# Filler matmuls on the tensor engine at the stage hand-overs and before the differential-attention output transposes

A Trainium2 kernel in raw Bass, reviewed for correctness before it was run.

## The reference

~~~python
import math
import jax, jax.numpy as jnp
from jax import lax
import numpy as np
D_MODEL = 1024
BATCH = 1
SEQ = 512
DEPTH = 2
DEC_BATCH = 1
DEC_SEQ = 32
PAST_LEN = 512
CHUNK = 64
BAND_CHUNKS = 8
WINDOW_A = BAND_CHUNKS * CHUNK
HA = 8
DHA = 64
HB = 4
DHB = 64
HC = 4
DHC = 128
N_MEM = 256
REL_CLIP = 128
D_FF = 2816
QBLOCK = 128
D_MIX = HA * DHA + HB * 2 * DHB
D_IN = 3 * HA * DHA + 3 * HB * 2 * DHB
EPS = 1e-6
NEG_INF = -1e30
kernel_name = 'streaming_hybrid_band_diff_encoder'
def rmsnorm(x, g):
    xf = x.astype(jnp.float32)
    y = xf * lax.rsqrt(jnp.mean(xf * xf, axis=-1, keepdims=True) + EPS)
    return (y * g.astype(jnp.float32)).astype(x.dtype)
def swiglu(x, w_gu, w_dn):
    gate, up = jnp.split(x @ w_gu, 2, axis=-1)
    return (jax.nn.silu(gate) * up) @ w_dn
def ffn_half(x, g_pre, g_post, w_gu, w_dn):
    return x + 0.5 * rmsnorm(swiglu(rmsnorm(x, g_pre), w_gu, w_dn), g_post)
def alibi_slopes():
    return jnp.asarray(2.0 ** (-8.0 * np.arange(1, HB + 1) / HB), dtype=jnp.float32)
def rel_bias_lookup(table, rel):
    idx = jnp.clip(rel, -REL_CLIP, REL_CLIP) + REL_CLIP
    return table[:, idx].astype(jnp.float32)
def band_attention_prompt(q, k, v, rel_table):
    B, T = q.shape[:2]
    nc = T // CHUNK
    band = (BAND_CHUNKS + 1) * CHUNK
    qc = q.reshape(B, nc, CHUNK, HA, DHA)
    pad = ((0, 0), (WINDOW_A, 0), (0, 0), (0, 0))
    kp = jnp.pad(k, pad).reshape(B, nc + BAND_CHUNKS, CHUNK, HA, DHA)
    vp = jnp.pad(v, pad).reshape(B, nc + BAND_CHUNKS, CHUNK, HA, DHA)
    kb = jnp.concatenate([kp[:, o:o + nc] for o in range(BAND_CHUNKS + 1)], axis=2)
    vb = jnp.concatenate([vp[:, o:o + nc] for o in range(BAND_CHUNKS + 1)], axis=2)
    i = jnp.arange(CHUNK)
    j = jnp.arange(band)
    bias = rel_bias_lookup(rel_table, i[:, None] - (j[None, :] - WINDOW_A))
    k_pos = (jnp.arange(nc)[:, None] - BAND_CHUNKS) * CHUNK + j[None, :]
    s = jnp.einsum('bcqhd,bckhd->bchqk', qc, kb).astype(jnp.float32) * DHA ** -0.5 + bias
    s = jnp.where((k_pos >= 0)[None, :, None, None, :], s, NEG_INF)
    p = jax.nn.softmax(s, axis=-1)
    o = jnp.einsum('bchqk,bckhd->bcqhd', p.astype(vb.dtype), vb)
    return o.reshape(B, T, HA, DHA)
def band_attention_sample(q, k, v, cache_k, cache_v, past_len, rel_table):
    W = cache_k.shape[1]
    S = q.shape[1]
    k_all = jnp.concatenate([cache_k, k], axis=1)
    v_all = jnp.concatenate([cache_v, v], axis=1)
    q_pos = past_len + jnp.arange(S)
    k_pos = past_len - W + jnp.arange(W + S)
    bias = rel_bias_lookup(rel_table, q_pos[:, None] - k_pos[None, :])
    s = jnp.einsum('bqhd,bkhd->bhqk', q, k_all).astype(jnp.float32) * DHA ** -0.5 + bias
    p = jax.nn.softmax(s, axis=-1)
    return jnp.einsum('bhqk,bkhd->bqhd', p.astype(v_all.dtype), v_all)
def diff_attention(q, k, v, q_pos, k_pos, lam):
    B, Tq = q.shape[:2]
    qb = min(QBLOCK, Tq)
    nb = Tq // qb
    q_blocks = jnp.moveaxis(q.reshape(B, nb, qb, HB, 2, DHB), 1, 0)
    pos_blocks = q_pos.reshape(nb, qb)
    k_chunk = k_pos // CHUNK
    slopes = alibi_slopes()
    def attend_block(args):
        qblk, qp = args
        s = jnp.einsum('bqhid,bkhid->bihqk', qblk, k).astype(jnp.float32) * DHB ** -0.5
        dist = jnp.abs(qp[:, None] - k_pos[None, :]).astype(jnp.float32)
        s = s - slopes[:, None, None] * dist
        visible = k_chunk[None, :] <= (qp // CHUNK)[:, None]
        s = jnp.where(visible, s, NEG_INF)
        p = jax.nn.softmax(s, axis=-1)
        a = p[:, 0] - lam * p[:, 1]
        return jnp.einsum('bhqk,bkhe->bqhe', a.astype(v.dtype), v)
    o = lax.map(attend_block, (q_blocks, pos_blocks))
    return jnp.moveaxis(o, 0, 1).reshape(B, Tq, HB, 2 * DHB)
def cross_attend(q, mem_k, mem_v):
    s = jnp.einsum('bthd,bmhd->bhtm', q, mem_k).astype(jnp.float32) * DHC ** -0.5
    p = jax.nn.softmax(s, axis=-1)
    return jnp.einsum('bhtm,bmhd->bthd', p.astype(mem_v.dtype), mem_v)
def memory_kv(mem, g, w_ckv):
    B = mem.shape[0]
    mk, mv = jnp.split(rmsnorm(mem, g) @ w_ckv, 2, axis=-1)
    return mk.reshape(B, N_MEM, HC, DHC), mv.reshape(B, N_MEM, HC, DHC)
def trunk_layer(l, x, mem_k, mem_v, cache, norm_g, w_ffn_gu, w_ffn_dn, w_in, rel_bias,
                diff_lambda, subln_g, w_out, w_cq, w_co):
    g = norm_g[l]
    x = ffn_half(x, g[0], g[1], w_ffn_gu[l, 0], w_ffn_dn[l, 0])
    u = rmsnorm(x, g[2])
    B, T = u.shape[:2]
    qa, ka, va, qb, kb, vb = jnp.split(u @ w_in[l], 6, axis=-1)
    qa = qa.reshape(B, T, HA, DHA)
    ka = ka.reshape(B, T, HA, DHA)
    va = va.reshape(B, T, HA, DHA)
    qb = qb.reshape(B, T, HB, 2, DHB)
    kb = kb.reshape(B, T, HB, 2, DHB)
    vb = vb.reshape(B, T, HB, 2 * DHB)
    lam_init = 0.8 - 0.6 * math.exp(-0.3 * l)
    lp = diff_lambda[l].astype(jnp.float32)
    lam = jnp.exp(jnp.sum(lp[0] * lp[1])) - jnp.exp(jnp.sum(lp[2] * lp[3])) + lam_init
    if cache is None:
        oa = band_attention_prompt(qa, ka, va, rel_bias[l])
        pos = jnp.arange(T)
        ob = diff_attention(qb, kb, vb, pos, pos, lam)
        keep = min(WINDOW_A, T)
        new_state = (ka[:, T - keep:], va[:, T - keep:], kb, vb)
    else:
        ca_k, ca_v, cb_k, cb_v = cache
        past_len = cb_k.shape[1]
        oa = band_attention_sample(qa, ka, va, ca_k, ca_v, past_len, rel_bias[l])
        kb_all = jnp.concatenate([cb_k, kb], axis=1)
        vb_all = jnp.concatenate([cb_v, vb], axis=1)
        ob = diff_attention(qb, kb_all, vb_all, past_len + jnp.arange(T), jnp.arange(past_len + T), lam)
        new_state = (ka, va, kb, vb)
    ob = rmsnorm(ob, subln_g[l]) * (1.0 - lam_init)
    mix = jnp.concatenate([oa.reshape(B, T, HA * DHA), ob.reshape(B, T, HB * 2 * DHB)], axis=-1) @ w_out[l]
    x = x + rmsnorm(mix, g[3])
    qc = (rmsnorm(x, g[4]) @ w_cq[l]).reshape(B, T, HC, DHC)
    oc = cross_attend(qc, mem_k, mem_v).reshape(B, T, HC * DHC) @ w_co[l]
    x = x + rmsnorm(oc, g[5])
    x = ffn_half(x, g[6], g[7], w_ffn_gu[l, 1], w_ffn_dn[l, 1])
    return x, new_state
def setup_inputs(seed: int = 0) -> dict:
    key = jax.random.key(seed)
    ks = jax.random.split(key, 21)
    def nrm(k, shape, scale):
        return jax.random.normal(k, shape, jnp.float32) * scale
    wa = min(WINDOW_A, PAST_LEN)
    return {
        'x_prompt': nrm(ks[0], (BATCH, SEQ, D_MODEL), 1.0),
        'x_sample': nrm(ks[1], (DEC_BATCH, DEC_SEQ, D_MODEL), 1.0),
        'mem_prompt': nrm(ks[2], (BATCH, N_MEM, D_MODEL), 1.0),
        'cache_a_k': nrm(ks[3], (DEPTH, DEC_BATCH, wa, HA, DHA), 1.0),
        'cache_a_v': nrm(ks[4], (DEPTH, DEC_BATCH, wa, HA, DHA), 1.0),
        'cache_b_k': nrm(ks[5], (DEPTH, DEC_BATCH, PAST_LEN, HB, 2, DHB), 1.0),
        'cache_b_v': nrm(ks[6], (DEPTH, DEC_BATCH, PAST_LEN, HB, 2 * DHB), 1.0),
        'cache_mem_k': nrm(ks[7], (DEPTH, DEC_BATCH, N_MEM, HC, DHC), 1.0),
        'cache_mem_v': nrm(ks[8], (DEPTH, DEC_BATCH, N_MEM, HC, DHC), 1.0),
        'norm_g': 1.0 + nrm(ks[9], (DEPTH, 8, D_MODEL), 0.05),
        'w_ffn_gu': nrm(ks[10], (DEPTH, 2, D_MODEL, 2 * D_FF), D_MODEL ** -0.5),
        'w_ffn_dn': nrm(ks[11], (DEPTH, 2, D_FF, D_MODEL), D_FF ** -0.5),
        'w_in': nrm(ks[12], (DEPTH, D_MODEL, D_IN), D_MODEL ** -0.5),
        'rel_bias': nrm(ks[13], (DEPTH, HA, 2 * REL_CLIP + 1), 0.1),
        'diff_lambda': nrm(ks[14], (DEPTH, 4, DHB), 0.1),
        'subln_g': 1.0 + nrm(ks[15], (DEPTH, 2 * DHB), 0.05),
        'w_out': nrm(ks[16], (DEPTH, D_MIX, D_MODEL), D_MIX ** -0.5),
        'mem_norm_g': 1.0 + nrm(ks[17], (DEPTH, D_MODEL), 0.05),
        'w_cq': nrm(ks[18], (DEPTH, D_MODEL, HC * DHC), D_MODEL ** -0.5),
        'w_ckv': nrm(ks[19], (DEPTH, D_MODEL, 2 * HC * DHC), D_MODEL ** -0.5),
        'w_co': nrm(ks[20], (DEPTH, HC * DHC, D_MODEL), (HC * DHC) ** -0.5),
    }
def reference(x_prompt, x_sample, mem_prompt, cache_a_k, cache_a_v, cache_b_k, cache_b_v,
              cache_mem_k, cache_mem_v, norm_g, w_ffn_gu, w_ffn_dn, w_in, rel_bias, diff_lambda,
              subln_g, w_out, mem_norm_g, w_cq, w_ckv, w_co):
    xp = x_prompt
    xs = x_sample
    p_ak, p_av, p_bk, p_bv, p_mk, p_mv = [], [], [], [], [], []
    s_ak, s_av, s_bk, s_bv = [], [], [], []
    for l in range(DEPTH):
        mk, mv = memory_kv(mem_prompt, mem_norm_g[l], w_ckv[l])
        xp, st_p = trunk_layer(l, xp, mk, mv, None, norm_g, w_ffn_gu, w_ffn_dn, w_in, rel_bias,
                               diff_lambda, subln_g, w_out, w_cq, w_co)
        xs, st_s = trunk_layer(l, xs, cache_mem_k[l], cache_mem_v[l],
                               (cache_a_k[l], cache_a_v[l], cache_b_k[l], cache_b_v[l]),
                               norm_g, w_ffn_gu, w_ffn_dn, w_in, rel_bias,
                               diff_lambda, subln_g, w_out, w_cq, w_co)
        p_ak.append(st_p[0]); p_av.append(st_p[1]); p_bk.append(st_p[2]); p_bv.append(st_p[3])
        p_mk.append(mk); p_mv.append(mv)
        s_ak.append(st_s[0]); s_av.append(st_s[1]); s_bk.append(st_s[2]); s_bv.append(st_s[3])
    return (xp, xs,
            jnp.stack(p_ak), jnp.stack(p_av), jnp.stack(p_bk), jnp.stack(p_bv),
            jnp.stack(p_mk), jnp.stack(p_mv),
            jnp.stack(s_ak), jnp.stack(s_av), jnp.stack(s_bk), jnp.stack(s_bv))
_drawn_inputs = setup_inputs
def setup_inputs(seed=0):
    import zlib
    import numpy as np
    out = dict(_drawn_inputs(seed))
    spreads = {}
    factors = {'rel_bias': 5.054}
    for name, (base, spread) in spreads.items():
        noise = np.random.default_rng([zlib.crc32(name.encode()), seed]).standard_normal(out[name].shape)
        drawn = base * np.exp(spread * noise) if base else spread * noise
        out[name] = __import__('jax').numpy.asarray(drawn.astype(out[name].dtype))
    for name, factor in factors.items():
        out[name] = (out[name] * factor).astype(out[name].dtype)
    return out
~~~

## The kernel before

This version passed the check below.

Parts that the change does not touch are left out, as marked.

~~~python
import math
import numpy as np
import concourse.bass as bass
import concourse.mybir as mybir
F32 = mybir.dt.float32
F32R = mybir.dt.float32r
ACT = mybir.ActivationFunctionType
ALU = mybir.AluOpType
AX = mybir.AxisListType
DEPTH, D, DFF = 2, 1024, 2816
SEQ, SAMPLE, NMEM, PAST = 512, 32, 256, 512
T = SEQ + SAMPLE
H = T // 2
KD = D // 128
KF = DFF // 128
NT = SEQ // 128
TABW = 640
EPS = 1e-6
MASKED = -1e30
SLOPES = [2.0 ** (-8.0 * (h + 1) / 4) for h in range(4)]
LAM_INIT = [0.8 - 0.6 * math.exp(-0.3 * n) for n in range(DEPTH)]
GU, DN, IN, OUT, CKV, CQ, CO = 22, 8, 12, 4, 4, 2, 2
AT_IN = GU + DN
AT_OUT = AT_IN + IN
AT_CKV = AT_OUT + OUT
AT_CQ = AT_CKV + CKV
AT_CO = AT_CQ + CQ
AT_FFN = [0, AT_CO + CO]
PAIRS = AT_FFN[1] + GU + DN
DNB = KF // 2
GROUPS = (0, 128, 144)
R_BANK = 6
FFN_PIECES = [(m, None) for m in range(7)] + [(7, 0), (7, 1)]
OUT_PIECES = [(m, None) for m in range(8)]
CO_PIECES = [(m, None) for m in range(4)] + [(m, 0) for m in range(4, 8)] + [(m, 1) for m in range(4, 8)]
PIECES = (FFN_PIECES, OUT_PIECES, CO_PIECES, FFN_PIECES)
Y_AT = [sum(len(p) for p in PIECES[:n]) for n in range(5)]
S_AT = [sum(len(p) - 1 for p in PIECES[:n]) for n in range(5)]
# ... lines 39 to 52 left out
def schedule():
# ... lines 54 to 64 left out
    def run(units, caches, outs_after):
        turn_at = [t + 2 for t in range(len(units))]
        steps = []
        for t in range(turn_at[-1] + 3):
# ... lines 69 to 72 left out
            if t < len(units):
# ... lines 74 to 77 left out
                for m in range(2 if u["kind"] == "B" else 1):
# ... lines 79 to 82 left out
                    n_probs[u["kind"]] += 1
                    s["before"] = probs_owner.get(s["place"])
                    probs_owner[s["place"]] = u
                    if u["kind"] != "C":
# ... lines 87 to 120 left out
OWN, CROSS, TOTAL, OWN_COUNT, SLOT_USERS, UNITS = schedule()
def build(nc, x_prompt, x_sample, mem_prompt, cache_a_k, cache_a_v, cache_b_k, cache_b_v,
# ... lines 123 to 148 left out
    inv_x = place("inv_x", [128, 6])
    ident = place("ident", [128, 128])
    ones = place("ones", [128, 128])
    eps = place("eps", [128, 1])
# ... lines 153 to 213 left out
    SQ = (sq_gu, sq_in, sq_cq, sq_gu)
# ... lines 215 to 225 left out
    psum = nc.alloc_psum_tensor("psum", [128, 8, 512], F32)
    flat = psum[:, :, :].rearrange("p b n -> p (b n)")
    rev_dram = nc.dram_tensor("bias_rev_dram", [16, 768], F32, kind="Internal").ap()
    tab_dram = nc.dram_tensor("bias_tab_dram", [16, 128, TABW], F32, kind="Internal").ap()
    def sem(name):
        return nc.alloc_semaphore(name)
# ... lines 232 to 277 left out
    def banks(b, n=H):
        return psum[:, b:b + 2, 0:n]
    def slot_ap(slot, rows, n, start=0):
        return flat[0:rows, slot * 1024 + start:slot * 1024 + start + n]
# ... lines 282 to 301 left out
    CQ_BANK = (0, 2, 4, 2)
# ... lines 303 to 311 left out
    def _(sp):
# ... lines 313 to 350 left out
        for s in range(2):
            load(0, s, w_gu_v[0][:, :, s * DFF:s * DFF + 128], first=True)
        for l in range(DEPTH):
            base = l * PAIRS
# ... lines 355 to 383 left out
            pair(base + AT_OUT, w_out_v[l], 3)
            tiles(base + AT_CKV, w_ckv_v[l], CKV)
            tiles(base + AT_CQ, w_cq_v[l], CQ)
            with sp.Fori(0, CO) as j:
                for s in range(2):
                    load(base + AT_CO + j, s, w_co_v[l][:, :, bass.ds(j * 512 + s * 256, 256)])
            ffn(l, 1)
            if l + 1 < DEPTH:
                for s in range(2):
                    load(base + PAIRS, s, w_gu_v[(l + 1) * 2][:, :, s * DFF:s * DFF + 128])
    @block.gpsimd
    def _(pool):
        pool.memset(ident[:, :], 0.0).then_inc(iden, 1)
        pool.memset(ones[:, :], 1.0).then_inc(consts, 1)
        pool.memset(eps[:, :], EPS).then_inc(consts, 1)
        pool.wait_ge(iden, 1)
        pool.affine_select(out=ident[:, :], in_=ident[:, :], compare_op=ALU.not_equal, fill=1.0,
                           base=0, pattern=[[-1, 128]], channel_multiplier=1).then_inc(iden, 1)
        pool.dma_start(gains_nat[0:16, :], norm_g.rearrange("l i d -> (l i) d")).then_inc(setup_loaded, 16)
        pool.dma_start(gains_nat[16:18, :], mem_norm_g).then_inc(setup_loaded, 16)
        pool.dma_start(sub_nat[:, :], subln_g).then_inc(setup_loaded, 16)
        pool.dma_start(lam_in[:, :, :, :].rearrange("p l a d -> p (l a d)"),
                       diff_lambda.rearrange("(o l) a d -> o (l a d)", o=1).broadcast_to([128, DEPTH * 4 * 64])
                       ).then_inc(setup_loaded, 16)
        pool.dma_start(bias_in[:, :], rel_bias.rearrange("l h n -> (l h) n")).then_inc(setup_loaded, 16)
        pool.iota(dist[:, :], [[-1, TABW]], base=PAST, channel_multiplier=1,
                  allow_small_or_imprecise_dtypes=True).then_inc(dist_ready, 1)
        pool.memset(q_pad[:, :, :, :], 0.0).then_inc(consts, 1)
        pool.memset(masktile[:, :], MASKED).then_inc(consts, 1)
        pool.wait_ge(rev_ready, 2)
        pool.dma_start(rev_dram[:, 0:767], bias_rev[:, :]).then_inc(rev_stored, 16)
        pool.wait_ge(rev_stored, 16)
        pool.dma_start(tab_dram, bass.AP(rev_dram.tensor, 127, [[768, 16], [-1, 128], [1, TABW]])
                       ).then_inc(tab_made, 16)
        pool.wait_ge(tab_made, 16)
        pool.wait_ge(consts, 4)
        pool.dma_start(tab_dram[:, 0:64, 576:640].rearrange("t p w -> p t w"),
                       masktile[:, :].rearrange("p (t w) -> p t w", t=1).broadcast_to([64, 16, 64])
                       ).then_inc(tab_masked, 16)
        def store_keys(l, g, prompt, sample):
            pool.wait_ge(nat_kept, l * 32 + g * 16 + 8)
            settled(pool)
            pool.dma_start(prompt[l].rearrange("(i p) n -> p i n", p=128), k_nat[:, 0:NT, :]).then_inc(k_stored, 16)
            settled(pool)
            pool.dma_start(sample[l], k_nat[0:SAMPLE, NT, :]).then_inc(k_stored, 16)
        def store_values(l, g, prompt, sample):
            pool.wait_ge(nat_kept, l * 32 + g * 16 + 16)
            settled(pool)
            pool.dma_start(prompt[l].rearrange("(i p) n -> p i n", p=128),
                           v_nat[:, 0:NT, g * 512:(g + 1) * 512]).then_inc(v_stored, 16)
            settled(pool)
            pool.dma_start(sample[l], v_nat[0:SAMPLE, NT, g * 512:(g + 1) * 512]).then_inc(v_stored, 16)
        def pad_query(l, it):
            u, (side, place_) = it["of"], it["pad"]
            part = slice(64 * side, 64 * side + 64)
            tile = u["h"] // 2 if u["kind"] == "A" else 8 + u["h"]
            rows = rows_of(u["i"])
            if it["pad_free"] is not None:
                pool.wait_ge(slot_ready, l * TOTAL["slot"] + it["pad_free"] + 1)
                settled(pool)
            pool.tensor_copy(q_pad[part, side, place_, 0:rows], qk[part, tile, u["i"] * 128:u["i"] * 128 + rows]
                             ).then_inc(q_padded, 1)
        k_outs = [(fl(p_a_k), fl(s_a_k)), (fl2(p_b_k), fl2(s_b_k))]
        v_outs = [(fl(p_a_v), fl(s_a_v)), (fl(p_b_v), fl(s_b_v))]
        for l in range(DEPTH):
            store_keys(l, 0, *k_outs[0])
            store_values(l, 0, *v_outs[0])
            store_keys(l, 1, *k_outs[1])
            pool.wait_ge(qk_kept, l * 16 + 16)
            settled(pool)
            for it in SLOT_USERS:
                if "pad" in it:
                    pad_query(l, it)
                    if it["biased"] == 5:
                        store_values(l, 1, *v_outs[1])
            pool.wait_ge(kv_nat, l * 8 + 4)
            settled(pool)
            pool.dma_start(fl(p_mem_k)[l].rearrange("(k p) n -> p k n", p=128), mk_nat[:, :, :]).then_inc(mem_stored, 16)
            pool.wait_ge(kv_nat, l * 8 + 8)
            settled(pool)
            pool.dma_start(fl(p_mem_v)[l].rearrange("(k p) n -> p k n", p=128), mv_nat[:, :, :]).then_inc(mem_stored, 16)
            pool.wait_ge(mem_stored, l * 32 + 32)
        pool.wait_ge(k_stored, 64 * DEPTH)
        pool.wait_ge(v_stored, 64 * DEPTH)
        pool.wait_ge(mem_stored, 32 * DEPTH)
    @block.tensor
    def _(pe):
        def turn(out, src):
            rows = src.shape[0]
            return pe.transpose(out, src, ident[0:rows, 0:rows])
        def chunk(pair, slot, bank, inputs, blocks, first, last, count=None):
            pe.wait_ge(w_lo_ready, 2 * pair + slot + 1)
            for b, k in enumerate(blocks):
                if count:
                    count(k)
                product(slot, b, bank, inputs(k), first and b == 0, last and b == len(blocks) - 1)
            return pe_last[0]
        pe_last = [None]
        def product(slot, b, bank, xs, start, stop, half=None):
            hi, lo = xs
            wh = w_hi[:, slot, b * 128:(b + 1) * 128]
            wl = w_lo[:, slot, b * 128:(b + 1) * 128]
            n = hi.shape[-1]
            halves = [(0, H), (H, T)] if n == T else [(0, n)]
            for w, xx, s0, s1 in ((wh, hi, start, False), (wh, lo, False, False), (wl, hi, False, stop)):
                for part, (c0, c1) in enumerate(halves):
                    if half in (None, part):
                        pe_last[0] = pe.matmul(psum[:, bank + part, 0:c1 - c0], w, xx[:, c0:c1], start=s0, stop=s1)
        def half_chunk(pair, slot, bank, inputs, blocks, half, first, last, before=None):
            pe.wait_ge(w_lo_ready, 2 * pair + slot + 1)
            for b, k in enumerate(blocks):
                if before:
                    before(k)
                product(slot, b, bank, inputs(k), first and b == 0, last and b == len(blocks) - 1, half)
            return pe_last[0]
        def token_sums(sums, half, bank, col):
            for i, start in enumerate(GROUPS):
                t = half * H + start
                mm = pe.matmul(psum[:, bank, col + i:col + i + 1], sums[:, t:t + 128], ones[:, 0:1], start=True, stop=True)
            return mm
        def spread(cols, col, bank):
            for i in range(2):
                turn(psum[:, bank, i * 128:(i + 1) * 128], cols[:, col + i:col + i + 1].broadcast_to([128, 128]))
            return pe.matmul(psum[:, bank, 256:H], cols[:, col + 2:col + 3].broadcast_to([128, 128]),
                             ident[:, 112:128], start=True, stop=True)
        def norm_y(l, st, half):
            p = len(PIECES[st]) - 1 if half or st == 1 else piece_of(st, 7, 0)
            pe.wait_ge(y_summed, s_count(l, st, p))
            token_sums(sumsq, half, 4 + half, 0).then_inc(y_norm, 1)
        def spread_y(l, st, half):
            pe.wait_ge(y_inverse, 8 * l + 2 * st + half + 1)
            pe.wait_ge(y_ready, y_count(l, st, len(PIECES[st]) - 1 if half else piece_of(st, 7, None if st == 1 else 0)))
            spread(inv_y, 3 * half, R_BANK + half).then_inc(y_spread, 1)
        def norm_x(q, bank):
            pe.wait_ge(x_summed, 6 * q + 6)
            token_sums(sumx, 0, bank, 0)
            token_sums(sumx, 1, bank, 3).then_inc(x_norm, 1)
        def spread_x(q, half, bank):
            pe.wait_ge(x_inverse, q + 1)
            spread(inv_x, 3 * half, bank).then_inc(x_spread, 1)
        def first_chunks(pair, q, before=None, between=None):
            def arrived(half):
                def wait(k):
                    pe.wait_ge(u_lo_ready, 16 * q + 8 * half + k + 1)
                    if before and half == 0 and k == 4:
                        before()
                return wait
            half_chunk(pair, 0, 0, u_in, range(KD), 0, True, True, arrived(0))
            if between:
                between()
            half_chunk(pair, 1, 2, u_in, range(KD), 0, True, True)
            half_chunk(pair, 0, 0, u_in, range(KD), 1, True, True, arrived(1)).then_inc(chunk_done, 1)
            half_chunk(pair, 1, 2, u_in, range(KD), 1, True, True).then_inc(chunk_done, 1)
        def u_in(k):
            return u_hi[:, k, :], u_lo[:, k, :]
        def h_in(k):
            return h_hi[:, k, :], h_lo[:, k, :]
        def ffn(l, f):
            q = 4 * l + 3 * f
            n = 2 * l + f
            st = 3 * f
            base = l * PAIRS + AT_FFN[f]
            def tile(pair, bank, local):
                for s in range(2):
                    pe.wait_ge((gate_scaled, up_scaled)[s], n * KF + local - 1)
                    chunk(pair, s, bank + 2 * s, u_in, range(KD), True, True).then_inc(chunk_done, 1)
            late_norms(base, q)
            chunk(base + 1, 0, 4, u_in, range(KD), True, True).then_inc(chunk_done, 1)
            norm_x(q, 7)
            def early(k):
                if k == 4:
                    spread_x(q, 0, 7)
            half_chunk(base + 1, 1, 6, u_in, range(KD), 0, True, True, early)
            pe.wait_ge(r_pre_kept, 2 * q + 1)
            spread_x(q, 1, 7)
            pe.wait_ge(r_pre_kept, 2 * q + 2)
            half_chunk(base + 1, 1, 6, u_in, range(KD), 1, True, True).then_inc(chunk_done, 1)
            with pe.Fori(1, GU // 2) as j:
                tile(base + 2 * j, 0, 2 * j)
                tile(base + 2 * j + 1, 4, 2 * j + 1)
            pe.wait_ge(h_lo_ready, (n + 1) * KF - 1)
            for m in range(2):
                down(l, st, n, base + GU + m, m, m)
            with pe.Fori(1, 3) as j:
                for m in range(2):
                    down(l, st, n, base + GU + 2 * j + m, m, 2 * j + m)
            down(l, st, n, base + GU + 6, 0, 6)
            pair = base + GU + 7
            pe.wait_ge(y_ready, y_count(l, st, 5))
            half_chunk(pair, 0, 2, h_in, range(DNB), 0, True, False)
            half_chunk(pair, 1, 2, h_in, range(DNB, KF), 0, False, True).then_inc(half_done, 1)
            half_chunk(pair, 0, 2, h_in, range(DNB), 1, True, False).then_inc(chunk_done, 1)
            norm_y(l, st, 0)
            def early(k):
                if k == DNB + 5:
                    spread_y(l, st, 0)
            half_chunk(pair, 1, 2, h_in, range(DNB, KF), 1, False, True, early).then_inc(chunk_done, 1)
        def late_norms(pair, q):
            l, st = divmod(q - 1, 4)
            if q:
                first_chunks(pair, q, lambda: norm_y(l, st, 1), lambda: spread_y(l, st, 1))
            else:
                first_chunks(pair, q)
        def down(l, st, n, pair, parity, m):
            if not (isinstance(m, int) and m < 2):
                pe.wait_ge(y_ready, l * Y_AT[4] + Y_AT[st] + m - 1)
            chunk(pair, 0, 2 * parity, h_in, range(DNB), True, False).then_inc(chunk_done, 1)
            pe.wait_ge(h_lo_ready, (n + 1) * KF)
            chunk(pair, 1, 2 * parity, h_in, range(DNB, KF), False, True).then_inc(chunk_done, 1)
        def attention(l, steps):
            for step in steps:
                for it in step["uses"]:
                    slot = it["slot"] % 2
                    if it["slot"] >= 2:
                        pe.wait_ge(*slot_free(it["slot"] - 2, l))
                    if it["use"] == "cache":
                        tile, width = it["tile"], 128
                        if it["of_kind"] == "C":
                            pe.wait_ge(cmk_loaded, l * 16 + 16)
                            src = cmk_nat[:, tile, :]
                        else:
                            pe.wait_ge(kc_loaded[tile % 2], l * 64 + 32 * (it["of_kind"] == "B") + 16 * (tile // 2 + 1))
                            src = kc_nat[:, tile % 2, :]
                        for m in range(4):
                            mm = turn(slot_ap(slot, 128, 128, m * 128), src[:, m * 128:(m + 1) * 128])
                    elif it["use"] == "out":
                        if it["tile"] >= 4:
                            pe.wait_ge(head_normed, l * 8 + 2 * (it["tile"] - 3))
                        elif it["slot"] < OWN_COUNT["slot"]:
                            pe.wait_ge(o_kept, l * TOTAL["unit"] + 2 * (NT + 1) * (it["tile"] + 1))
                        else:
                            pe.wait_ge(o_kept, l * TOTAL["unit"] + OWN_COUNT["unit"] + (NT + 1) * (it["tile"] + 1))
                        for i in range(NT + 1):
                            mm = turn(slot_ap(slot, 128, rows_of(i), i * 128),
                                      o_nat[0:rows_of(i), it["tile"] % 4, i, :])
                    else:
                        mm = score(l, it, slot)
                    mm.then_inc(slot_ready, 1)
                for u in step["turn"]:
                    ub, rows = u["unit"] % 2, rows_of(u["i"])
                    if u["kind"] == "B":
                        pe.wait_ge(combined, l * TOTAL["combined"] + u["combined"] + 1)
                    else:
                        pe.wait_ge(expd, l * TOTAL["expd"] + u["scores"][0]["expd"] + 1)
                    if u["unit"] == 0:
                        pe.wait_ge(nat_kept, l * 32 + 32)
                    if u["unit"] >= 2:
                        pe.wait_ge(turned_kept, l * TOTAL["turned"] + UNITS[u["unit"] - 2]["turned"])
                    settled(pe)
                    p = probs_at(u["scores"][0])
                    n = keys_of(u)
                    for k in range((n + 127) // 128):
                        keys = min(128, n - k * 128)
                        mm = turn(psum[0:keys, 4 + ub, k * rows:(k + 1) * rows], p[0:rows, k * 128:k * 128 + keys])
                    mm.then_inc(turned, 1)
                for u in step["value"]:
                    ub, rows, h = u["unit"] % 2, rows_of(u["i"]), u["h"]
                    pe.wait_ge(turned_kept, l * TOTAL["turned"] + u["turned"])
                    if u["unit"] >= 2:
                        pe.wait_ge(o_kept, l * TOTAL["unit"] + u["unit"] - 1)
                    n = keys_of(u)
                    if u["i"] == NT:
                        if u["kind"] == "C":
                            pe.wait_ge(cmv_loaded, l * 16 + 16)
                        else:
                            pe.wait_ge(vc_loaded, l * 32 + (16 if u["kind"] == "A" else 32))
                    tiles = (n + 127) // 128
                    tile = h // 2 if u["kind"] == "A" else h
                    for k in range(tiles):
                        keys = min(128, n - k * 128)
                        at_ = tile * 128 + (512 if u["kind"] == "B" else 0)
                        if u["kind"] == "C":
                            v = (mv_nat if u["i"] < NT else cmv)[:, k, h * 128:(h + 1) * 128]
                        elif u["i"] == NT and k < 4:
                            v = vc[:, k, tile * 128:(tile + 1) * 128]
                        else:
                            v = v_nat[0:keys, k, at_:at_ + 128]
                        mm = pe.matmul(psum[0:rows, 6 + ub, 0:128],
                                       probs_t[0:keys, ub, k * rows:(k + 1) * rows], v,
                                       start=k == 0, stop=k == tiles - 1)
                    mm.then_inc(values_done, 1)
        def score(l, it, slot):
            u = it["of"]
            h, i = u["h"], u["i"]
            rows, frames = rows_of(i), slice(i * 128, i * 128 + rows_of(i))
            if u["kind"] == "C":
                if i == NT:
                    pe.wait_ge(cache_kept, l * TOTAL["cache"] + TOTAL["cache"])
                keys = (mk_t if i < NT else cmk_t)[:, h, :]
                return pe.matmul(slot_ap(slot, rows, NMEM), qc[:, h, frames], keys, start=True, stop=True)
            tile, base, cached = (h // 2, 0, 4) if u["kind"] == "A" else (h, 8, 8)
            pe.wait_ge(q_padded, l * TOTAL["biased"] + it["biased"] + 1)
            q = q_pad[:, it["pad"][0], it["pad"][1], 0:rows]
            k = qk[:, base + 4 + tile, :]
            if i < NT:
                return pe.matmul(slot_ap(slot, rows, keys_of(u)), q, k[:, 0:keys_of(u)], start=True, stop=True)
            pe.wait_ge(cache_kept, l * TOTAL["cache"] + cached)
            pe.matmul(slot_ap(slot, rows, PAST), q, kc_t[:, tile, :], start=True, stop=True)
            return pe.matmul(slot_ap(slot, rows, SAMPLE, PAST), q, k[:, SEQ:T], start=True, stop=True)
        pe.wait_ge(iden, 2)
        pe.wait_ge(consts, 4)
        pe.wait_ge(setup_loaded, 80)
        for k in range(KD):
            turn(psum[:, 4, k * 18:(k + 1) * 18], gains_nat[:, k * 128:(k + 1) * 128])
        turn(psum[:, 4, KD * 18:KD * 18 + 2], sub_nat[:, :]).then_inc(setup_t, 1)
        pe.wait_ge(x_loaded, 32)
        for k in range(KD):
            if k >= 2:
                pe.wait_ge(x_ready, k - 1)
            for i in range(NT + 1):
                mm = turn(slot_ap(k % 2, 128, rows_of(i), i * 128),
                          x_nat[0:rows_of(i), i, k * 128:(k + 1) * 128])
            mm.then_inc(x_turned, 1)
        pe.wait_ge(x_ready, KD)
        pe.wait_ge(setup_vals, 5)
        for l in range(DEPTH):
            base = l * PAIRS
            ffn(l, 0)
            def turn_fresh(g, m):
                index = g * 8 + m - 4
                pe.wait_ge(fresh_ready, l * 24 + g * 12 + m + 1)
                par = m % 2
                if not (isinstance(g, int) and g == 0 and m < 6):
                    pe.wait_ge(nat_kept, l * 32 + 2 * index - 2)
                for i in range(NT + 1):
                    mm = turn(flat[0:rows_of(i), 2048 + par * 1024 + i * 128:2048 + par * 1024 + i * 128 + 128],
                              fresh[:, par, i * 128:i * 128 + rows_of(i)])
                mm.then_inc(fresh_turned, 1)
            q = 4 * l + 1
            def norms(k):
                if k == 3:
                    norm_x(q, 4)
                if k == 6:
                    spread_x(q, 0, 4)
                    spread_x(q, 1, 5)
            for g in range(2):
                for m in range(12):
                    if g or m >= 3:
                        pe.wait_ge(fresh_ready, l * 24 + g * 12 + m - 1)
                    if g == 0 and m == 0:
                        late_norms(base + AT_IN, q)
                    elif g or m >= 2:
                        chunk(base + AT_IN + g * 6 + m // 2, m % 2, in_bank(g, m), u_in, range(KD), True, True,
                              norms if (g, m) == (0, 2) else None).then_inc(chunk_done, 1)
                    if g == 0 and m == 5:
# ... lines 729 to 736 left out
            for m in range(KD):
                if m >= 2:
                    pe.wait_ge(y_ready, y_count(l, 1, m - 2))
                if m in (5, 6):
                    pe.wait_ge(mem_normed, l * 2 + 2)
                    for k in range(4 * (m - 5), 4 * (m - 4)):
                        if k >= 4:
                            pe.wait_ge(m_lo_ready, l * 8 + k - 3)
                        for i in range(2):
                            mm = turn(psum[:, 4 + k % 4, i * 128:(i + 1) * 128], mem[:, i, k * 128:(k + 1) * 128])
                        mm.then_inc(mem_turned, 1)
                chunk(base + AT_OUT + m // 2, m % 2, 2 * (m % 2), u_in, range(KD), True, True).then_inc(chunk_done, 1)
            def memory_norms(k):
                pe.wait_ge(m_lo_ready, l * 8 + k + 1)
# ... lines 751 to 755 left out
            for m in range(KD + 1):
                if m < KD:
                    if m >= 2:
                        pe.wait_ge(kv_kept, l * 8 + m - 1)
                    chunk(base + AT_CKV + m // 2, m % 2, m % 2, lambda k: (m_hi[:, k, :], m_lo[:, k, :]), range(KD),
                          True, True, count=memory_norms if m == 0 else None).then_inc(chunk_done, 1)
                if m == 0:
                    spread_y(l, 1, 0)
                    spread_y(l, 1, 1)
                if m >= 1:
# ... lines 766 to 770 left out
                    for i in range(2):
                        mm = turn(psum[:, 2 + t % 2, i * 128:(i + 1) * 128], src[:, i * 128:(i + 1) * 128])
                    mm.then_inc(kv_turned, 1)
            q = 4 * l + 2
# ... lines 775 to 777 left out
            for m in range(2, 4):
                if m == 3:
                    spread_x(q, 0, 6)
                    spread_x(q, 1, 7)
                    pe.wait_ge(qc_ready, l * 4 + 2)
                chunk(base + AT_CQ + 1, m % 2, CQ_BANK[m], u_in, range(KD), True, True).then_inc(chunk_done, 1)
            pe.wait_ge(qc_ready, l * 4 + 4)
            attention(l, CROSS)
# ... lines 786 to 820 left out
    def _(act):
# ... lines 822 to 828 left out
        def keep_y(y, l, st, p, post, bank):
            m, half = PIECES[st][p]
            cols = half_of(half)
            if m >= 2:
                before = (m - 2, half) if (m - 2, half) in PIECES[st] else (m - 2, None)
                act.wait_ge(y_summed, s_count(l, st, piece_of(st, *before)))
            if half is None:
                src, sq, dst = banks(bank), two(square[:, m % 2, :]), two(y[:, m, :])
            else:
                src, sq, dst = psum[:, bank + half, 0:H], square[:, m % 2, cols], y[:, m, cols]
            act.activation(sq, src, ACT.Square).then_inc(y_squared, 1)
            act.activation(dst, src, ACT.Copy, scale=gains[:, m, post:post + 1]).then_inc(y_ready, 1)
        def root_of_y(l, st, half):
            act.wait_ge(y_norm, 8 * l + 2 * st + half + 1)
            act.activation(root_y[:, 3 * half:3 * half + 3], psum[:, 4 + half, 0:3], ACT.Sqrt, bias=eps[:, :], scale=1.0 / D
                           ).then_inc(y_root, 1)
        def root_of_x(q, bank):
            act.wait_ge(x_norm, q + 1)
            act.activation(root_x[:, :], psum[:, bank, 0:6], ACT.Sqrt, bias=eps[:, :], scale=1.0 / D).then_inc(x_root, 1)
        def keep_r(q, half, bank):
            act.wait_ge(x_spread, 2 * q + half + 1)
            copy(r_pre[:, half_of(half)], psum[:, bank, 0:H]).then_inc(r_pre_kept, 1)
        def high(q, half, k, gain):
            act.wait_ge(x_ready, 8 * q + (4 * half + k // 2 + 1 if q else k + 1))
# ... lines 853 to 879 left out
        def ffn(l, f, post, gain):
# ... lines 881 to 894 left out
            keep_r(q, 1, 7)
            tile(base, 0, 0, first=True)
            tile(base + 1, 1, 1)
            with act.Fori(1, GU // 2 - 1) as j:
# ... lines 899 to 923 left out
        def attention(l, steps):
            for step in steps:
                for it in step["uses"]:
# ... lines 927 to 931 left out
                    if u["kind"] == "C":
                        act.wait_ge(negated, l * 20 + it["unit_here"] + 1)
                        if it["before"]:
                            act.wait_ge(turned, l * TOTAL["unit"] + it["before"]["unit"] + 1)
                        act.activation(p, slot_ap(it["slot"] % 2, rows, n), ACT.Exp, bias=negmax[0:rows, s % 8:s % 8 + 1],
                                       accum_out=rowsum[0:rows, s % 8:s % 8 + 1]).then_inc(expd, 1)
# ... lines 938 to 945 left out
                for u in step["turn"]:
# ... lines 947 to 950 left out
                    full = n // 128 * rows
                    copy(probs_t[:, ub, 0:full], psum[:, 4 + ub, 0:full]).then_inc(turned_kept, 1)
                    if n % 128:
                        copy(probs_t[0:n % 128, ub, full:full + rows], psum[0:n % 128, 4 + ub, full:full + rows]
                             ).then_inc(turned_kept, 1)
        def scale_table(l, h):
# ... lines 957 to 960 left out
        for s in range(2):
            cut_hi(0, s, first=True)
        act.wait_ge(dist_ready, 1)
        act.activation(dist[:, :], dist[:, :], ACT.Abs).then_inc(dist_ready, 1)
# ... lines 965 to 975 left out
        for l in range(DEPTH):
# ... lines 977 to 994 left out
            for m in range(KD):
# ... lines 996 to 1003 left out
                if m in (5, 6):
                    for k in range(4 * (m - 5), 4 * (m - 4)):
                        act.wait_ge(mem_turned, l * 8 + k + 1)
                        act.activation(m_hi[:, k, :], psum[:, 4 + k % 4, 0:NMEM], ACT.Copy, scale=gains[:, k, 9:10]).then_inc(m_hi_ready, 1)
                act.wait_ge(chunk_done, 2 * (base + AT_OUT) + m + 1)
                keep_y(y_mix, l, 1, m, 3, 2 * (m % 2))
# ... lines 1010 to 1062 left out
    def _(dve):
# ... lines 1064 to 1087 left out
        def update_half(l, st, y, half, gain, between=None):
            q = 4 * l + st + 1
            cols = half_of(half)
            r = psum[:, R_BANK + half, 0:H].rearrange("p (o n) -> p o n", o=1).broadcast_to([128, 2, H])
            dve.wait_ge(y_spread, 8 * l + 2 * st + half + 1)
            for p in range(4):
# ... lines 1094 to 1125 left out
        def ffn(l, f, gain):
# ... lines 1127 to 1148 left out
            dve.wait_ge(r_pre_kept, 2 * q + 2)
            tile(base, 0, 0, first=True)
            tile(base + 1, 1, 1)
            with dve.Fori(1, GU // 2 - 1) as j:
# ... lines 1153 to 1208 left out
        def bias(l, it, slot):
# ... lines 1210 to 1221 left out
            else:
                head = u["h"]
                dve.wait_ge(tab_scaled, l * 4 + head + 1)
            if it["before"]:
                dve.wait_ge(turned, l * TOTAL["unit"] + it["before"]["unit"] + 1)
            settled(dve)
            start = PAST - 128 * u["i"]
# ... lines 1229 to 1255 left out
        def keep_values(l, u):
# ... lines 1257 to 1265 left out
            else:
                part = slice(0, 128)
                out = o_nat[0:rows, h, i, :]
            dve.tensor_scalar(out, psum[0:rows, 6 + u["unit"] % 2, part], rowinv[0:rows, col], None,
                              ALU.mult).then_inc(o_kept, 1)
            if u["kind"] == "B":
# ... lines 1272 to 1296 left out
        dve.wait_ge(setup_t, 1)
        dve.tensor_copy(gains_all[:, :, :], psum[:, 4, 0:KD * 18].rearrange("p (k n) -> p k n", k=KD)).then_inc(setup_vals, 1)
        for n in range(DEPTH):
            dve.tensor_scalar(sub_all[:, n:n + 1], psum[:, 4, KD * 18 + n:KD * 18 + n + 1], 1.0 - LAM_INIT[n], None,
                              ALU.mult).then_inc(setup_vals, 1)
        dve.wait_ge(setup_vals, 5)
# ... lines 1303 to 1312 left out
        for l in range(DEPTH):
# ... lines 1314 to 1325 left out
            for g in range(2):
                for m in range(12):
# ... lines 1328 to 1332 left out
                    if w >= 2:
                        before = w - 2
                        bg, bm = divmod(before, 12)
                        if bm < 8:
                            dve.wait_ge(qk_kept, l * 16 + bg * 8 + bm + 1)
# ... lines 1338 to 1358 left out
            for m in range(KD):
                if m in (5, 6):
                    for k in range(4 * (m - 5), 4 * (m - 4)):
                        dve.wait_ge(m_hi_ready, l * 8 + k + 1)
                        stt(m_lo[:, k, :], psum[:, 4 + k % 4, 0:NMEM], gains[:, k, 9:10], m_hi[:, k, :].bitcast(F32),
                            ALU.mult, ALU.subtract).then_inc(m_lo_ready, 1)
                add_y(l, 1, m)
# ... lines 1366 to 1372 left out
            def memory_tile(m):
                if m < KD:
# ... lines 1375 to 1377 left out
                    dst = mk_t[:, m, :] if m < 4 else mv_t[:, m % 2, :]
                    dve.tensor_copy(dst, psum[:, m % 2, 0:NMEM]).then_inc(kv_kept, 1)
                    cut_lo(base + AT_CKV + m // 2 + 1, m % 2)
                if m >= 1:
                    t = m - 1
                    dve.wait_ge(kv_turned, l * 8 + t + 1)
                    dst = (mk_nat if t < 4 else mv_nat)[:, :, (t % 4) * 128:(t % 4 + 1) * 128]
                    dve.tensor_copy(dst, psum[:, 2 + t % 2, 0:NMEM].rearrange("p (i n) -> p i n", i=2)).then_inc(kv_nat, 1)
            recip_y(l, 1, 0)
            recip_y(l, 1, 1)
# ... lines 1388 to 1435 left out
_INS = ["x_prompt", "x_sample", "mem_prompt", "cache_a_k", "cache_a_v", "cache_b_k", "cache_b_v",
        "cache_mem_k", "cache_mem_v", "norm_g", "w_ffn_gu", "w_ffn_dn", "w_in", "rel_bias",
        "diff_lambda", "subln_g", "w_out", "mem_norm_g", "w_cq", "w_ckv", "w_co"]
_OUTS = [(1, SEQ, D), (1, SAMPLE, D), (DEPTH, 1, SEQ, 8, 64), (DEPTH, 1, SEQ, 8, 64),
         (DEPTH, 1, SEQ, 4, 2, 64), (DEPTH, 1, SEQ, 4, 128), (DEPTH, 1, NMEM, 4, 128), (DEPTH, 1, NMEM, 4, 128),
         (DEPTH, 1, SAMPLE, 8, 64), (DEPTH, 1, SAMPLE, 8, 64), (DEPTH, 1, SAMPLE, 4, 2, 64), (DEPTH, 1, SAMPLE, 4, 128)]
def kernel(**inputs):
# ... lines 1443 to 1448 left out
    for name in _INS:
        a = _np.ascontiguousarray(inputs[name])
        arrays[f"in_{name}"] = a
        args.append(nc.dram_tensor(f"in_{name}", a.shape, _mybir.dt.from_np(a.dtype), kind="ExternalInput").ap())
    for i, shape in enumerate(_OUTS):
        args.append(nc.dram_tensor(f"out_{i}", shape, _mybir.dt.float32, kind="ExternalOutput").ap())
# ... lines 1455 to 1458 left out
~~~

## The change

The tensor engine idles while the other engines finish a normalisation, and after such a gap its clock drops to half rate. The change adds `spin(n)`, which issues throwaway identity matmuls into columns 384:512 of PSUM bank 7, a region no result uses. It runs six before a stage's first chunks, twenty before their second token half, and ten before the first `out` transposes of the differential heads. The array should then stay busy through those waits and the real matmuls that follow should run at full clock.

~~~diff
--- before.py
+++ after.py
@@ -495,8 +495,11 @@
                 if before:
                     before(k)
                 product(slot, b, bank, inputs(k), first and b == 0, last and b == len(blocks) - 1, half)
             return pe_last[0]
+        def spin(n):
+            for _ in range(n):
+                pe.matmul(psum[:, 7, 384:512], ident[:, :], ident[:, :], start=True, stop=True)
         def token_sums(sums, half, bank, col):
             for i, start in enumerate(GROUPS):
                 t = half * H + start
                 mm = pe.matmul(psum[:, bank, col + i:col + i + 1], sums[:, t:t + 128], ones[:, 0:1], start=True, stop=True)
@@ -527,12 +530,16 @@
                     pe.wait_ge(u_lo_ready, 16 * q + 8 * half + k + 1)
                     if before and half == 0 and k == 4:
                         before()
                 return wait
+            if before:
+                spin(6)
             half_chunk(pair, 0, 0, u_in, range(KD), 0, True, True, arrived(0))
             if between:
                 between()
             half_chunk(pair, 1, 2, u_in, range(KD), 0, True, True)
+            if before:
+                spin(20)
             half_chunk(pair, 0, 0, u_in, range(KD), 1, True, True, arrived(1)).then_inc(chunk_done, 1)
             half_chunk(pair, 1, 2, u_in, range(KD), 1, True, True).then_inc(chunk_done, 1)
         def u_in(k):
             return u_hi[:, k, :], u_lo[:, k, :]
@@ -606,8 +613,10 @@
                             src = kc_nat[:, tile % 2, :]
                         for m in range(4):
                             mm = turn(slot_ap(slot, 128, 128, m * 128), src[:, m * 128:(m + 1) * 128])
                     elif it["use"] == "out":
+                        if it["tile"] == 4:
+                            spin(10)
                         if it["tile"] >= 4:
                             pe.wait_ge(head_normed, l * 8 + 2 * (it["tile"] - 3))
                         elif it["slot"] < OWN_COUNT["slot"]:
                             pe.wait_ge(o_kept, l * TOTAL["unit"] + 2 * (NT + 1) * (it["tile"] + 1))
~~~

## The check

The check is the build for the chip, then a run in the instruction-level simulator with its race detector on. The run must end, and the outputs must be finite and agree with the reference within bounds. The ways it can end:

A. it passes
B. a data race: two accesses to the same memory (SBUF, PSUM or DRAM) that nothing orders, a PSUM bank conflict among them
C. a semaphore race: a wait that different increments can meet, or an increment or clear that is not ordered with a wait and can change what the wait sees
D. deadlock or hang: instructions wait on each other for ever, whether the build finds the cycle, the simulator stops, or the run times out
E. NaN or inf turns up in an output or on the way
F. wrong values: finite, but they differ from the reference by more than the check allows
G. a read of memory that was never written or still holds another tile's data, or an access out of bounds
H. the build refuses the kernel: no space, an operand or instruction that the hardware rules do not allow, or a check of the builder such as low-precision accumulation
I. the chip stops the program with an error

## The review, before the run

**What spin touches.** `pe.matmul(psum[:, 7, 384:512], ident[:, :], ident[:, :], start=True, stop=True)` reads `ident`, which is final since `pe.wait_ge(iden, 2)`. It writes 128 fp32 columns of bank 7 on all 128 partitions. It waits on nothing and increments nothing.

**Safe by reading**
- Counts: no semaphore changes, and `pe_last` is not touched, so every `.then_inc(chunk_done, 1)` stays on its own matmul.
- Operands: fp32 with fp32, K=128, N=128, output inside one bank. `spread` already uses `ident` as a moving operand.
- Values: columns 384:512 are never read as a result. `spread` fills 0:272, values use 0:128, and gate/up tiles use 0:272.
- Accumulation: `start=True` clears the bits of bank 7, but no group is open there at any of the three calls. The groups open around `first_chunks` live in banks 0 to 3.
- NaN: identity times identity is finite.

**Bank 7 against other engines.** Disjoint columns do not settle this. The Trainium skill's PSUM page says that a tensor-engine write and a vector-engine read in the same bank and quadrant collide even at different columns, so ordering is needed per bank. The old code keeps to that rule. For example, `spread_x(q, 1, 7)` sits behind `pe.wait_ge(r_pre_kept, 2 * q + 1)`.

*`spin(6)`.* After an FFN, the last bank 7 users are the gate/up tiles. The `h_lo_ready` wait of `(n + 1) * KF` in `down` shows they have been consumed. `norm_y(l, st, 0)` uses bank 4 and `spread_y(l, st, 0)` uses bank 6. Bank 7 looks free.

*`spin(20)`.* Take q=1, so l=0 and st=0. The tensor engine's order is:
1. Half 0 of slot 0, with `norm_y(l, st, 1)` into bank 5 at k=4.
2. `between()`, which is `spread_y(l, st, 1)`. It writes bank `R_BANK + half` = 7, columns 0:272, and raises `y_spread` to 2.
3. `half_chunk(pair, 1, 2, u_in, range(KD), 0, True, True)`, 24 matmuls whose only wait is `w_lo_ready`.
4. `spin(20)` into bank 7.
5. Half 1 of slot 0, which waits for `u_lo_ready` through `arrived(1)`.

In `update_half` for half 1 the vector engine waits on `y_spread >= 8 * l + 2 * st + half + 1` = 2. It then reads `r = psum[:, R_BANK + half, 0:H]`, which is bank 7, through `for p in range(4)`. It can start as soon as step 2 ends.

The first visible tensor-engine wait that depends on that work is `arrived(1)`, after the spin. `norm_x(q, 7)` in `ffn` reuses bank 7 only after `x_summed` reaches `6 * q + 6`; the spin has no such wait. The spin is placed to fill the wait for half 1 of `u`, which is when these reads run.

One escape remains. If the vector engine produced `w_lo` for slot 1 only after `update_half` of half 1, step 3 would order the two. That code is not shown, but it would defeat running both half-0 chunks first.

*`spin(10)`.* It stands before the `head_normed` wait. Values of odd units go to bank `6 + ub` = 7, and `keep_values` reads `psum[0:rows, 6 + u["unit"] % 2, part]`. The value step waits for `o_kept` only up to `u["unit"] - 1`, so the two newest units, one of them odd, may be unread. OWN has 60 units by the head and tile counts, so the last is 59, in bank 7. If tile 4's output comes near the tail, this is a second unordered pair.

**Least trust:** `spin(20)` after `spread_y(l, st, 1)`. Bank 7 is the half-1 broadcast bank, so a write there needs proof that the vector engine has finished reading it. Passing would need a byte-granular check or an ordering in code not shown.

A 0.16, B 0.77, C 0.01, D 0.01, E 0.005, F 0.015, G 0.01, H 0.01, I 0.01

Forecast: B.

## The result

The version failed with a data race.

~~~text
PsumBankConflict: PSUM bank conflict (core 0): PE WRITE(psum) and the earlier DVE READ(psum) both use PSUM bank 7, partitions 0-31, and nothing orders them: the earlier instruction is DVE instruction #234 and engine PE is only synchronized with DVE instructions through #231. Two engines may not access one 2048-byte PSUM bank within the same 32-partition quadrant at the same time, reads included and whether or not their bytes overlap (here partitions 0-127 on DVE and 0-127 on PE): the bank is one single-ported RAM per partition and the hardware does not arbitrate. On trn2 the NEFF runs to completion and NRT reports TRAINIUM_NC_ERROR_TYPE_PSUM_COLLISION (NRT_EXEC_COMPLETED_WITH_ERR, code 1004), a colliding read can return corrupted data and a colliding Activation or DVE write is mostly dropped; measured for every pairing of a PE write, an Activation read or write and a DVE read or write in one block, clean across quadrants and across banks. Order the two with a semaphore wait, or put them on different banks. (neuron-cc's scheduler fences such pairs, in a pass concourse does not run; Tile serializes the accesses to each PSUM bank.)
Prior Instruction I-17580 : DVE TensorTensor out=[dt.float32@y_ffn_52_set+1360:[[4352, 128], [544, 2], [1, 272]]] in=[dt.float32@y_ffn_52_set+1360:[[4352, 128], [544, 2], [1, 272]], dt.float32@psum_set+3584:[[4096, 128], [0, 2], [1, 272]]] op=AluOpType.mult  update:S[y_normed]++1
Current Instruction I-2806 :  PE Matmult out=[dt.float32@psum_set+3968:[[4096, 128], [1, 128]]] in=[dt.float32@ident_64_set:[[128, 128], [1, 128]], dt.float32@ident_64_set:[[128, 128], [1, 128]]] start_tensor_calc=True stop_tensor_calc=True tile_size=(128, 128) tile_position=(0, 0) 
~~~

## The repair

A later version passed the same check. Against the failing version:

~~~diff
--- before.py
+++ after.py
@@ -490,21 +490,21 @@
                     if half in (None, part):
                         pe_last[0] = pe.matmul(psum[:, bank + part, 0:c1 - c0], w, xx[:, c0:c1], start=s0, stop=s1)
         def half_chunk(pair, slot, bank, inputs, blocks, half, first, last, before=None):
             pe.wait_ge(w_lo_ready, 2 * pair + slot + 1)
             for b, k in enumerate(blocks):
                 if before:
                     before(k)
                 product(slot, b, bank, inputs(k), first and b == 0, last and b == len(blocks) - 1, half)
             return pe_last[0]
-        def spin(n):
+        def spin(n, out):
             for _ in range(n):
-                pe.matmul(psum[:, 7, 384:512], ident[:, :], ident[:, :], start=True, stop=True)
+                pe.matmul(out, ident[:, :], ident[:, :], start=True, stop=True)
         def token_sums(sums, half, bank, col):
             for i, start in enumerate(GROUPS):
                 t = half * H + start
                 mm = pe.matmul(psum[:, bank, col + i:col + i + 1], sums[:, t:t + 128], ones[:, 0:1], start=True, stop=True)
             return mm
         def spread(cols, col, bank):
             for i in range(2):
                 turn(psum[:, bank, i * 128:(i + 1) * 128], cols[:, col + i:col + i + 1].broadcast_to([128, 128]))
             return pe.matmul(psum[:, bank, 256:H], cols[:, col + 2:col + 3].broadcast_to([128, 128]),
@@ -526,25 +526,25 @@
             spread(inv_x, 3 * half, bank).then_inc(x_spread, 1)
         def first_chunks(pair, q, before=None, between=None):
             def arrived(half):
                 def wait(k):
                     pe.wait_ge(u_lo_ready, 16 * q + 8 * half + k + 1)
                     if before and half == 0 and k == 4:
                         before()
                 return wait
             if before:
-                spin(6)
+                spin(6, psum[:, 0, 0:128])
             half_chunk(pair, 0, 0, u_in, range(KD), 0, True, True, arrived(0))
             if between:
                 between()
             half_chunk(pair, 1, 2, u_in, range(KD), 0, True, True)
             if before:
-                spin(20)
+                spin(20, psum[:, 1, 0:128])
             half_chunk(pair, 0, 0, u_in, range(KD), 1, True, True, arrived(1)).then_inc(chunk_done, 1)
             half_chunk(pair, 1, 2, u_in, range(KD), 1, True, True).then_inc(chunk_done, 1)
         def u_in(k):
             return u_hi[:, k, :], u_lo[:, k, :]
         def h_in(k):
             return h_hi[:, k, :], h_lo[:, k, :]
         def ffn(l, f):
             q = 4 * l + 3 * f
             n = 2 * l + f
@@ -609,19 +609,19 @@
                             pe.wait_ge(cmk_loaded, l * 16 + 16)
                             src = cmk_nat[:, tile, :]
                         else:
                             pe.wait_ge(kc_loaded[tile % 2], l * 64 + 32 * (it["of_kind"] == "B") + 16 * (tile // 2 + 1))
                             src = kc_nat[:, tile % 2, :]
                         for m in range(4):
                             mm = turn(slot_ap(slot, 128, 128, m * 128), src[:, m * 128:(m + 1) * 128])
                     elif it["use"] == "out":
                         if it["tile"] == 4:
-                            spin(10)
+                            spin(10, slot_ap(slot, 128, 128))
                         if it["tile"] >= 4:
                             pe.wait_ge(head_normed, l * 8 + 2 * (it["tile"] - 3))
                         elif it["slot"] < OWN_COUNT["slot"]:
                             pe.wait_ge(o_kept, l * TOTAL["unit"] + 2 * (NT + 1) * (it["tile"] + 1))
                         else:
                             pe.wait_ge(o_kept, l * TOTAL["unit"] + OWN_COUNT["unit"] + (NT + 1) * (it["tile"] + 1))
                         for i in range(NT + 1):
                             mm = turn(slot_ap(slot, 128, rows_of(i), i * 128),
                                       o_nat[0:rows_of(i), it["tile"] % 4, i, :])
~~~

## Why

**The fault.** Every call of `spin` writes one fixed place: `pe.matmul(psum[:, 7, 384:512], ident[:, :], ident[:, :], start=True, stop=True)`. No wait belongs to it. Bank 7 is also the half-1 broadcast bank, because `spread_y` writes `R_BANK + half` = 6 + 1.

**The two accesses.**
- The tensor engine's output starts at element 3968 of `psum`. That is 7 × 512 + 384, so it is a `spin` matmul.
- The vector engine's read starts at 3584 = 7 × 512, and its pattern `[[4096, 128], [0, 2], [1, 272]]` is `r` in `update_half` with half = 1.
- That instruction works on `y_ffn` from 1360 = 2 × 544 + 272: tiles 2 and 3, columns 272:544, which is half 1 again.

The columns are disjoint, but the rule applies per bank and quadrant.

**Which call.** The message does not name it, but code order narrows it. In `first_chunks` the tensor engine does this:
1. `spin(6)`.
2. `half_chunk` of slot 0, half 0.
3. `between()`, which is `spread_y(l, st, 1)`. It fills bank 7 and raises `y_spread`.
4. `half_chunk` of slot 1, half 0, which waits only for `w_lo_ready`.
5. `spin(20)`.
6. `half_chunk` of slot 0, half 1, with `arrived(1)` waiting for `u_lo_ready`.

The vector engine reads bank 7 after `dve.wait_ge(y_spread, 8 * l + 2 * st + half + 1)`, so after step 3. `spin(6)` of the same call comes before the broadcast exists. A later `spin` comes after `arrived(1)`, whose half-1 `u` is built from the updated `x`. That leaves `spin(20)`. The run bears out the missing order: the tensor engine is synchronised with the vector engine only through #231, and the read is #234. So the `w_lo_ready` wait of step 4 does not cover it.

The first call with `before` in code order is q = 1. The message does not state the trip, nor which of the twenty matmuls it was.

**The repair.** `spin` takes its output as an argument. The line that removes this report is `spin(20, psum[:, 1, 0:128])`. Bank 1 is what the next `half_chunk` writes: `bank + part` with bank 0 and half 1, beginning with `start=True`, in tensor-engine order. The filler values are therefore overwritten, and the later version's passing run reported no unordered use of bank 1 by another engine. After an FFN the previous contents of banks 0 and 1 have been read: `spread_y(l, st, 0)` waits for `y_ready` of piece (7, 0), which the scalar engine produces after piece 6. This cures the conflict, because the two accesses no longer share a bank.

`spin(6, psum[:, 0, 0:128])` follows the same idea but is not needed for the reported pair. `spin(10, slot_ap(slot, 128, 128))` writes the slot the transposes are about to fill, after the existing `pe.wait_ge(*slot_free(it["slot"] - 2, l))`. It too has nothing to do with the reported pair.

**Not settled.** The run ended at its first conflict. Whether `spin(10)`, or `spin(6)` on other trips, would also have raced in bank 7 is not shown, and changing only `spin(20)` is not run. The body of `update_half` is partly left out and that of `add_y` wholly.

## On a chip

It could do harm on a chip. The Trainium skill's PSUM page measures that a tensor-engine write and a vector-engine read in one bank and quadrant collide even on disjoint columns: the run ends with status 1004 and the colliding read mostly returns wrong data, here the normalisation factor for `y`. This needs the two to overlap in time, which the placement of `spin(20)` makes possible but which no run here shows.

## The review in hindsight

The forecast was right, and so was the place. The deciding step was to go through each call of `spin` by bank rather than by column, and to find that `spread_y(l, st, 1)` hands bank 7 to the vector engine just before `spin(20)`, with no wait on the reader before `arrived(1)`. The one escape it left open, `w_lo` of slot 1 being cut only after the update, is closed by the run: the tensor engine's synchronisation stops at #231, short of the read at #234.

There is one real gap. `spin(6)` was called free on the strength of "After an FFN, the last bank 7 users are the gate/up tiles." But `ffn(l, 1)` calls `late_norms` with q = 4l + 3, which follows cross-attention and its output projection, whose `cross_out(7, 6, 1)` writes bank 7 for the scalar engine to read in `keep_cross(11)`. That trip was not checked. It did not affect the forecast.

## What to carry to other kernels

Work whose result nobody reads still occupies a PSUM bank. When filler matmuls are added, list for each call site every access to that bank by another engine that may be unfinished, and which wait orders it; unused columns are no protection, since the Trainium skill's rule is to guard by bank and quadrant. A target worth checking is the bank that the next real matmul overwrites with `start=True`: check there that every earlier access by another engine has been waited for at that point, and that no accumulation group is open in that bank, since the filler's own `start=True` clears its written-bits.
